# A change to a kernel

A Trainium2 kernel in Tile. Each change is traced through the code before it is run; then its result is given, and at the end why.

## The inputs

From the reference program:

~~~python
D_MODEL = 1024
BATCH = 1
SEQ = 256
DEPTH = 2
MEM_LEN = 256
LRU_WIDTH = D_MODEL // 2
LRU_BLOCKS = 8
LRU_BLOCK_DIM = LRU_WIDTH // LRU_BLOCKS
LRU_CONV = 4
LRU_C = 8.0
NSA_HEADS = 8
NSA_KV_HEADS = 2
HEAD_DIM = 64
CMP_LEN = 32
CMP_STRIDE = 16
CMP_HIDDEN = 128
SEL_BLOCK = 64
SEL_TOP = 16
WINDOW = 512
NSA_QBLOCK = 64
ROPE_THETA = 500000.0
ROT_DIM = HEAD_DIM // 4
SC_WIDTH = D_MODEL
SC_CONV = 3
XA_HEADS = 4
XA_HEAD_DIM = D_MODEL // XA_HEADS
N_GROUPS = 4
EXPERTS_PER_GROUP = 4
N_EXPERTS = N_GROUPS * EXPERTS_PER_GROUP
TOP_K = 2
D_EXPERT = D_MODEL // 2
EPS = 1e-6
NEG = -1e30
FORCE = 1e9
N_EVEN = (DEPTH + 1) // 2
N_ODD = DEPTH // 2
MIX_WIDTH = LRU_WIDTH + NSA_HEADS * HEAD_DIM
EVEN_SPLITS = (LRU_WIDTH, LRU_WIDTH, NSA_HEADS * HEAD_DIM) + (NSA_KV_HEADS * HEAD_DIM,) * 6 + (NSA_HEADS * 3,)
EVEN_PROJ = int(sum(EVEN_SPLITS))
EVEN_OFFSETS = tuple(int(o) for o in np.cumsum(EVEN_SPLITS)[:-1])
kernel_name = 'hybrid_rglru_nsa_shortconv_hmoe'
~~~

The reference program's inputs, by name, type and shape:

~~~text
x: float32 [1, 256, 1024]
mem: float32 [1, 256, 1024]
positions: int32 [1, 256]
norm_mix: float32 [2, 1024]
norm_xattn: float32 [2, 1024]
norm_mem: float32 [2, 1024]
norm_ffn: float32 [2, 1024]
norm_final: float32 [1024]
even_w_in: float32 [1, 1024, 2328]
even_w_out: float32 [1, 1024, 1024]
lru_conv_w: float32 [1, 4, 512]
lru_conv_b: float32 [1, 512]
lru_w_r: float32 [1, 8, 64, 64]
lru_b_r: float32 [1, 512]
lru_w_i: float32 [1, 8, 64, 64]
lru_b_i: float32 [1, 512]
lru_lambda: float32 [1, 512]
nsa_cmp_pos_k: float32 [1, 32, 64]
nsa_cmp_w1_k: float32 [1, 2048, 128]
nsa_cmp_w2_k: float32 [1, 128, 64]
nsa_cmp_pos_v: float32 [1, 32, 64]
nsa_cmp_w1_v: float32 [1, 2048, 128]
nsa_cmp_w2_v: float32 [1, 128, 64]
odd_w_in: float32 [1, 1024, 3072]
odd_conv_w: float32 [1, 3, 1024]
odd_w_out: float32 [1, 1024, 1024]
xa_wq: float32 [2, 1024, 1024]
xa_wk: float32 [2, 1024, 1024]
xa_wv: float32 [2, 1024, 1024]
xa_wo: float32 [2, 1024, 1024]
moe_w_group: float32 [2, 1024, 4]
moe_b_group: float32 [2, 4]
moe_w_expert: float32 [2, 1024, 16]
moe_b_expert: float32 [2, 16]
moe_w_gate: float32 [2, 16, 1024, 512]
moe_w_up: float32 [2, 16, 1024, 512]
moe_w_down: float32 [2, 16, 512, 1024]
~~~

## The kernel

This version passes the check below. Parts that the changes do not touch are left out, as marked.

~~~python
from contextlib import ExitStack, nullcontext
import numpy as np
import concourse.bass as bass
import concourse.tile as tile
from concourse import mybir
from concourse._compat import with_exitstack
F32 = mybir.dt.float32
F32R = mybir.dt.float32r
BF16 = mybir.dt.bfloat16
I32 = mybir.dt.int32
AF = mybir.ActivationFunctionType
ALU = mybir.AluOpType
AX = mybir.AxisListType
PSUM = bass.MemoryType.PSUM
D = 1024
T = 256
TT = 2
J = 8
NEG = -1e30
EPS = 1e-6
NE = 16
DE = 512
CAP = 64
NX = 7
C_GELU = 0.7978845608028654
A_GELU = 0.044715
def bits(v, n):
    m, e = np.frexp(v)
    return float(np.ldexp(np.floor(np.ldexp(m, n)), int(e) - n))
def pieces(v, n, count):
    out = []
    for _ in range(count - 1):
        p = bits(v, n)
        out.append(p)
        v -= p
    out.append(float(np.float32(v)))
    return out
TWO_PI = pieces(6.283185307179586476925286766559, 10, 5)
INV_FREQ = [float(v) for v in (500000.0 ** (-np.arange(8) / 8.0)).astype(np.float32)]
@with_exitstack
def hybrid_trunk_kernel(ctx: ExitStack, tc: tile.TileContext, x, mem, positions, norm_mix, norm_xattn,
# ... lines 42 to 47 left out
    V, S, P, G = nc.vector, nc.scalar, nc.tensor, nc.gpsimd
    const = ctx.enter_context(tc.tile_pool(name="const", bufs=1))
    act8 = ctx.enter_context(tc.tile_pool(name="act8", bufs=4))
    kvp = ctx.enter_context(tc.tile_pool(name="kvp", bufs=1))
    spl = ctx.enter_context(tc.tile_pool(name="spl", bufs=3))
    sm = ctx.enter_context(tc.tile_pool(name="sm", bufs=2))
    wpool = ctx.enter_context(tc.tile_pool(name="wpool", bufs=6))
    psum = {t: ctx.enter_context(tc.tile_pool(name="ps" + t, bufs=n, space=PSUM))
            for t, n in (("A", 3), ("B", 2), ("C", 2), ("O", 1))}
    mctx = ExitStack()
    mix = mctx.enter_context(tc.tile_pool(name="mix", bufs=1))
    def bank(tag, name="ps"):
        return psum[tag].tile([128, 512], F32, tag=tag, name=name + tag)
    def busy(w, src, n):
        ps = bank("O", "busy")
        for _ in range(n):
            P.matmul(ps[:, 0:src.free_size()], w, src, start=True, stop=True)
    def b8(name, dt=F32):
        return act8.tile([128, 2048], dt, tag="b8", name=name)
    def x8(shape, name, dt=F32):
        return extra.tile(shape, dt, tag="x", name=name)
    def first(n=4000):
        return tc.high_priority(offset=n)
    ones_b = const.tile([128, 128], BF16, name="ones_b")
    V.memset(ones_b, 1.0)
    busy(ones_b, ones_b[:, None, :].to_broadcast([128, 4, 128]), 16)
    h = const.tile([128, TT, D], F32, name="h")
    for tt in range(TT):
        nc.sync.dma_start(h[:, tt, :], x[0, tt * 128:(tt + 1) * 128, :])
    jp = mix.tile([128, 128], I32, name="jp")
    G.iota(jp, pattern=[[1, 128]], base=0, channel_multiplier=-1)
    ident = const.tile([128, 128], F32, name="ident")
    V.tensor_scalar(ident, jp, 0.0, None, op0=ALU.is_equal)
    ident_b = mix.tile([128, 128], BF16, name="ident_b")
    V.tensor_copy(ident_b, ident)
    caus_b = mix.tile([128, 128], BF16, name="caus_b")
    V.tensor_scalar(caus_b, jp, 0.0, NEG, op0=ALU.is_gt, op1=ALU.mult)
    upper_b = const.tile([128, 128], BF16, name="upper_b")
    V.tensor_scalar(upper_b, jp, 0.0, None, op0=ALU.is_gt)
    iota64 = const.tile([128, CAP], F32, name="iota64")
    G.iota(iota64, pattern=[[1, CAP]], base=1, channel_multiplier=0, allow_small_or_imprecise_dtypes=True)
    earlier = const.tile([128, 4, 4], F32, name="earlier")
    G.iota(earlier, pattern=[[1, 4], [-1, 4]], base=0, channel_multiplier=0, allow_small_or_imprecise_dtypes=True)
    V.tensor_scalar(earlier, earlier, 0.0, None, op0=ALU.is_gt)
    cm_i = mix.tile([128, TT, 15], F32, name="cm_i")
    G.iota(cm_i, pattern=[[128, TT], [-16, 15]], base=-31, channel_multiplier=1,
           allow_small_or_imprecise_dtypes=True)
    cm01 = mix.tile([128, TT, 15], F32, name="cm01")
    V.tensor_scalar(cm01, cm_i, 0.0, None, op0=ALU.is_ge)
    cmneg = mix.tile([128, TT, 15], F32, name="cmneg")
    V.tensor_scalar(cmneg, cm_i, 0.0, NEG, op0=ALU.is_lt, op1=ALU.mult)
    two_id = const.tile([128, 20], F32, name="two_id")
    V.tensor_add(two_id, ident[:, 0:20], ident[:, 64:84])
    mhalf = const.tile([128, 2], F32, name="mhalf")
    V.memset(mhalf, -0.5)
    gains = {}
    def load_gain(nm, src, l):
        t = const.tile([128, J], F32, name=f"{nm}{l}")
        nc.sync.dma_start(t, src[l].rearrange("(p j) -> p j", j=J))
        gains[nm, l] = t
    rows = mix.tile([88, 128], F32, name="rows")
# ... lines 109 to 122 left out
    def load_router(l):
        t = const.tile([128, J, 20], F32, name=f"wr{l}")
        nc.sync.dma_start(t[:, :, 0:4], moe_w_group[l].rearrange("(p j) e -> p j e", j=J))
        nc.sync.dma_start(t[:, :, 4:20], moe_w_expert[l].rearrange("(p j) e -> p j e", j=J))
        wr.append(t)
        b = const.tile([128, 20], F32, name=f"rb{l}")
        nc.sync.dma_start(b[:, 0:4], moe_b_group[l:l + 1, :].broadcast_to([128, 4]))
        nc.sync.dma_start(b[:, 4:20], moe_b_expert[l:l + 1, :].broadcast_to([128, 16]))
        rb.append(b)
        G.tensor_mul(t, t, gains["ffn", l][:, :, None].to_broadcast([128, J, 20]))
    def square_sum(src, acc, eng):
        junk = (sm if eng == "S" else mix).tile([128, 512], BF16, name="junk" + eng, tag="junk" + eng, bufs=1)
        if eng == "S":
            S.activation(junk, src, AF.Square, accum_out=acc)
        else:
            V.scalar_tensor_tensor(junk, src, 1.0, src, op0=ALU.mult, op1=ALU.mult, accum_out=acc)
    def sumsq(src, engs="SV"):
        ss = sm.tile([128, 2, TT], F32, name="ss")
        for tt in range(TT):
            for half in range(2):
                square_sum(src[:, tt, half * 512:(half + 1) * 512], ss[:, half, tt:tt + 1], engs[half])
        return ss
    ss_of_h = []
    def h_add(tt, half, ps, ss=None):
        hs = h[:, tt, half * 512:(half + 1) * 512]
        V.tensor_add(hs, hs, ps)
        if ss is not None:
            square_sum(hs, ss[:, half, tt:tt + 1], "S")
    def new_ss():
        ss = sm.tile([128, 2, TT], F32, name="ss2")
        ss_of_h.append(ss)
        return ss
    def rstd_of(ss):
        ms = sm.tile([128, TT], F32, name="ms")
        V.tensor_add(ms, ss[:, 0, :], ss[:, 1, :])
        V.tensor_scalar(ms, ms, 1.0 / D, EPS, op0=ALU.mult, op1=ALU.add)
        rs = sm.tile([128, TT], F32, name="rs")
        G.tensor_tensor(rs, ms, mhalf, op=ALU.pow)
        return rs
    def norm_T(src, ss, g, name, xs, tags="BC"):
        rs = rstd_of(ss)
        V.tensor_scalar(xs[:, 0, :], src[:, 0, :], rs[:, 0:1], None, op0=ALU.mult)
# ... lines 165 to 179 left out
    def wtile(shape, name="w"):
        return wpool.tile(shape, F32, tag="w", name=name)
    def load_cols(w2d, c0, n, jlo, jn):
        t = wtile([128, jn, n])
        nc.sync.dma_start(t, w2d.rearrange("(p j) n -> p j n", j=J)[:, jlo:jlo + jn, c0:c0 + n])
        return t
    def load_blk(w2d, c0, n, klo, kn):
        t = wtile([128, kn, n])
        nc.sync.dma_start(t, w2d.rearrange("(k p) n -> p k n", p=128)[:, klo:klo + kn, c0:c0 + n])
        return t
    def split(t):
        a, n = t.shape[1], t.shape[2]
        hi = spl.tile([128, a, n], F32R, tag="hi", name="hi")
        lo = spl.tile([128, a, n], F32R, tag="lo", name="lo")
        S.copy(hi, t)
        V.tensor_sub(lo, t, hi.bitcast(F32))
        return hi, lo
    def unit_splits(t):
        n = t.shape[2]
        per = 1024 // n
        out = []
        for s0 in range(0, t.shape[1], per):
            hi, lo = split(t[:, s0:s0 + per, :])
            out += [(hi[:, jj], lo[:, jj]) for jj in range(per)]
        return out
    def proj_T(loads, xh, xl, ps):
        for load, k0 in loads:
            parts = unit_splits(load())
            for tt in range(TT):
                sl = slice(tt * 128, (tt + 1) * 128)
                for jj, (hi, lo) in enumerate(parts):
                    k = k0 + jj
                    P.matmul(ps[tt], xh[:, k, sl], hi, start=(k == 0), stop=False)
                    P.matmul(ps[tt], xh[:, k, sl], lo, start=False, stop=False)
                    P.matmul(ps[tt], xl[:, k, sl], hi, start=False, stop=(k == J - 1))
            yield
    def proj_F(loads, xh, xl, ps):
        for load, k0 in loads:
# ... lines 218 to 237 left out
            yield
    def col_loads(w2d, c0, n=512):
        if n == 256:
            return [(lambda: load_cols(w2d, c0, n, 0, 8), 0)]
        return [(lambda j0=j0: load_cols(w2d, c0, n, j0, 4), j0) for j0 in (0, 4)]
    def blk_loads(w2d, c0):
        return [(lambda k0=k0: load_blk(w2d, c0, 512, k0, 4), k0) for k0 in (0, 4)]
    def gen_F(w2d, c0, n, xh, xl, use):
        ps = [bank("A", "F").rearrange("p (f t) -> p f t", f=2) for _ in range(n // 256)]
        for last, _ in enumerate(proj_F(col_loads(w2d, c0, n), xh, xl, ps)):
            if last == (0 if n == 256 else 1):
                for i, b in enumerate(ps):
                    use(i, b)
            yield
    def gen_T(loads, xh, xl, use):
        ps = [bank("A", "T") for _ in range(TT)]
        for last, _ in enumerate(proj_T(loads, xh, xl, ps)):
            if last == 1:
                for tt in range(TT):
                    use(tt, ps[tt])
            yield
    def run(gen, n=10 ** 6):
        for _ in range(n):
            if next(gen, 0) == 0:
                return
    kv_tiles = {}
    def gen_kv(l):
        m = kvp.tile([128, 2048], F32, tag="VM", name=f"mem{l}").rearrange("p (t d) -> p t d", t=TT)
        for tt in range(TT):
# ... lines 267 to 269 left out
        KT = kvp.tile([128, J, T], F32, tag="KT", name="KT")
        for half in range(2):
            def use(i, b):
                S.copy(KT[:, half * 4 + 2 * i:half * 4 + 2 * i + 2, :], b)
            yield from gen_F(xa_wk[l], half * 512, 512, mh, ml, use)
        VM = kvp.tile([128, TT, D], F32, tag="VM", name="VM")
        kv_tiles[l] = KT, VM
        for half in range(2):
            def use(tt, b):
                S.copy(VM[:, tt, half * 512:(half + 1) * 512], b)
            yield from gen_T(col_loads(xa_wv[l], half * 512), mh, ml, use)
    def out_proj(loads_of, xh, xl):
        ss = new_ss()
        for half in range(2):
            def use(tt, b):
                h_add(tt, half, b, ss)
            run(gen_T(loads_of(half), xh, xl, use))
    def cross_attn(l, kv, n_before, n_mid):
# ... lines 288 to 292 left out
            def use(i, b):
                S.copy(qT[:, half * 4 + 2 * i:half * 4 + 2 * i + 2, :], b)
            run(gen_F(xa_wq[l], half * 512, 512, xh, xl, use))
        run(kv, n_mid)
        KT, VM = kv_tiles[l]
        Pt = x8([128, TT, 4, T], "Pt")
        PT = x8([128, 2, 4, T], "PT")
        scale = 1.0 / 16.0
        units = [(tt, hp) for tt in range(TT) for hp in range(2)]
        sco = {}
        def score(u):
            tt, hp = units[u]
            s = sco[u] = bank("B", "s").rearrange("p (h m) -> p h m", h=2)
            for hh in range(2):
                hd = 2 * hp + hh
                for k in range(2):
                    P.matmul(s[:, hh, :], qT[:, 2 * hd + k, tt * 128:(tt + 1) * 128], KT[:, 2 * hd + k, :],
                             start=(k == 0), stop=(k == 1))
        with first():
            score(0)
            score(1)
            for u, (tt, hp) in enumerate(units):
                s = sco.pop(u)
                mx = sm.tile([128, 2], F32, name="xmx")
                V.tensor_reduce(mx, s, axis=AX.X, op=ALU.max)
                nm = sm.tile([128, 2], F32, name="xnm")
                V.tensor_scalar(nm, mx, -scale, None, op0=ALU.mult)
                su = sm.tile([128, 2], F32, name="xsu")
# ... lines 321 to 323 left out
                rc = sm.tile([128, 2], F32, name="xrc")
# ... lines 325 to 347 left out
    def route(mp, l, hT, rs, between):
        lg_ps = bank("C", "lg")[:, 0:T]
        lgT = mp.tile([128, T], F32, name="lgT", tag="s2", bufs=3)
# ... lines 351 to 360 left out
        for tt in range(TT):
            P.matmul(lp[:, tt, :], lgT[:, tt * 128:(tt + 1) * 128], two_id, start=True, stop=True)
        busy(ident, lgT, 8)
        def small(name, *shape):
            return sm.tile([128] + list(shape), F32, name=name, bufs=1)
        NG = 5 * TT
        lo = small("lo", NG, 4)
        for tt in range(TT):
# ... lines 369 to 371 left out
        scratch = mp.tile([128, 512], F32, name="scratch", tag="s2", bufs=3)
        above, ties = (scratch[:, i * 160:(i + 1) * 160].rearrange("p (g e f) -> p g e f", e=4, f=4) for i in (0, 1))
        V.tensor_tensor(ties, a, b, op=ALU.is_equal)
        V.tensor_mul(ties, ties, earlier[:, None, :, :].to_broadcast([128, NG, 4, 4]))
        V.tensor_tensor(above, a, b, op=ALU.is_gt)
        V.tensor_add(above, above, ties)
        rank = small("rank", NG, 4)
        V.tensor_reduce(rank, above, axis=AX.X, op=ALU.add)
        one, s12 = small("one", NG, 4), small("s12", NG, 4)
        V.tensor_scalar(one, rank, 0.0, None, op0=ALU.is_equal)
        V.tensor_scalar(s12, rank, 1.0, None, op0=ALU.is_le)
        def experts(x):
            return x.rearrange("p (t g) e -> p t g e", t=TT)[:, :, 1:5, :]
        def group_of(x):
            return x.rearrange("p (t g) e -> p t g e", t=TT)[:, :, 0, :]
        shape = [128, TT, 4, 4]
        gsel = group_of(one)[:, :, :, None].to_broadcast(shape)
        selb = sm.tile([128, TT, NE], BF16, name="selb", bufs=1)
# ... lines 390 to 396 left out
        posm = small("posm", TT, NE)
        V.scalar_tensor_tensor(posm, cps[:, 0:2, :], 1.0, selb, op0=ALU.add, op1=ALU.mult)
        m1, m2 = small("m1", NG), small("m2", NG)
        V.tensor_reduce(m1, lo, axis=AX.X, op=ALU.max)
# ... lines 401 to 407 left out
        V.tensor_reduce(m2, second, axis=AX.X, op=ALU.add)
        gs = small("gs", TT)
        V.tensor_reduce(gs, gx, axis=AX.X, op=ALU.add)
# ... lines 411 to 414 left out
        V.tensor_scalar(wa, m2, 1.0, None, op0=ALU.add)
# ... lines 416 to 422 left out
        G.tensor_add(two, two, first_w)
        gate = small("gate", TT, NE)
        G.tensor_tensor(gate.rearrange("p t (g e) -> p t g e", g=4), experts(two), gsel, op=ALU.mult)
        cmax = small("cmax", 1)
        V.tensor_reduce(cmax, cps[:, 2, :], axis=AX.X, op=ALU.max)
        over = sm.tile([128, 1], I32, name="over", bufs=1)
        V.tensor_scalar(over, cmax, float(-CAP), None, op0=ALU.add)
        return gate, posm, over
    def dispatch(mp, l, xs, gate, posm, e0, n):
        Pm = mp.tile([128, TT, n, CAP], F32R, name="Pm", tag="s2", bufs=3)
        PG = mp.tile([128, TT, n, CAP], F32, name="PG", tag="s2", bufs=3)
        for tt in range(TT):
            V.tensor_tensor(Pm[:, tt], iota64[:, None, :].to_broadcast([128, n, CAP]),
                            posm[:, tt, e0:e0 + n, None].to_broadcast([128, n, CAP]), op=ALU.is_equal)
            G.tensor_tensor(PG[:, tt], Pm[:, tt].bitcast(F32),
                            gate[:, tt, e0:e0 + n, None].to_broadcast([128, n, CAP]), op=ALU.mult)
        N = n * CAP
        Xg = [mp.tile([128, J, 128], F32, name="XgT", tag="XgT", bufs=2) for _ in range(n // 2)]
        per = 512 // N
        def gather(lo, hi):
            for j0 in range(lo, hi, per):
                ps = bank("B", "g").rearrange("p (j s) -> p j s", j=per)
                for jj in range(per):
                    i = 0
                    for tt in range(TT):
                        for part in xs:
                            P.matmul(ps[:, jj, :], part[:, tt, :, j0 + jj],
                                     Pm[:, tt].rearrange("p e s -> p (e s)"), start=(i == 0), stop=(i == 3))
                            i += 1
                for jj in range(per):
                    j = j0 + jj
                    for pi in range(n // 2):
                        src, g = ps[:, jj, pi * 128:(pi + 1) * 128], gains["ffn", l][:, j:j + 1]
                        if j % 2:
                            S.activation(Xg[pi][:, j, :], src, AF.Copy, scale=g)
                        else:
                            V.tensor_scalar(Xg[pi][:, j, :], src, g, None, op0=ALU.mult)
        pairs = [[X] for X in Xg]
        def rest():
            gather(J // 2, J)
            for pi in range(n // 2):
                PT = mp.tile([128, T], F32R, name="PT", bufs=2)
                gsl = mp.tile([128, 1], F32, name="gsl", bufs=3)
                pj = sm.tile([128, T], BF16, name="pj", tag="junkS", bufs=1)
                ptp = bank("C", "pt")[:, 0:T]
                for tt in range(TT):
                    P.transpose(ptp[:, tt * 128:(tt + 1) * 128],
                                PG[:, tt, 2 * pi:2 * pi + 2, :].rearrange("p e s -> p (e s)"), ident)
                V.tensor_scalar(PT, ptp, 0.0, None, op0=ALU.is_gt)
                S.activation(pj, ptp, AF.Copy, accum_out=gsl)
                pairs[pi] += [PT, gsl]
        gather(0, J // 2)
        return pairs, rest
    DOWN = [(0, D, 0, 2), (0, D, 2, 2)]
    DOWN_LAST = [(0, 512, 0, 4), (512, 512, 0, 2), (512, 512, 2, 2)]
    DOWN_ROWS = [(c0, 512, j, 1) for c0 in (0, 512) for j in range(4)]
    def pair_chunks(l, e0, step, down):
        for w3 in (moe_w_gate[l], moe_w_up[l]):
            for j0 in range(0, J, step):
                for i in range(2):
                    yield [step, DE], w3[e0 + i].rearrange("(p j) f -> p j f", j=J)[:, j0:j0 + step, :]
        w3 = [moe_w_down[l][e0 + i].rearrange("(p j) n -> p j n", j=4) for i in range(2)]
        for c0, cn, j0, jn in down:
            for i in range(2):
                yield [jn, cn], w3[i][:, j0:j0 + jn, c0:c0 + cn]
    class Stream:
        def __init__(self, chunks, ring):
            self.chunks, self.ring, self.n, self.ready = chunks, ring, 0, []
            for _ in ring:
                self.load()
        def load(self):
            c = next(self.chunks, None)
            if c is None:
                return
# ... lines 497 to 501 left out
            for i, (pool, tag) in enumerate(slot):
                t = pool.tile([128, n, cols], F32, tag=tag, name="we")
# ... lines 504 to 506 left out
        def take(self, n):
            out, self.ready = self.ready[:n], self.ready[n:]
            return out
        def used(self, n):
            for _ in range(n):
                self.load()
    class Direct:
        def __init__(self, chunks, pool):
            self.chunks, self.pool = chunks, pool
        def take(self, n):
            t = self.pool.tile([128, n, 1, 512], F32, tag="XgT", name="wov", bufs=2)
            for i in range(n):
                nc.sync.dma_start(t[:, i], next(self.chunks)[1])
            return [[t[:, i, 0, :]] for i in range(n)]
        def used(self, n):
            pass
    def expert_pair(mp, stream, pair, step, cuts, ss=None, rest=None):
        XgT = pair[0]
        acc = {}
        for nm in "gu":
            acc[nm] = bank("A", "e" + nm)
            for j0 in range(0, J, step):
                with first() if rest else nullcontext():
                    ws = stream.take(2)
                    for jj in range(step):
                        j = j0 + jj
                        for i in range(2):
                            P.matmul(acc[nm][i * 64:(i + 1) * 64, :], XgT[:, j, i * 64:(i + 1) * 64], ws[i][jj],
                                     start=(j == 0), stop=(j == J - 1))
                    stream.used(2)
                    if rest:
                        rest()
                        rest = None
        PT, gsl = pair[1:]
        hs = mp.tile([128, DE], F32, name="hs", tag="s2", bufs=3)
        S.activation(hs, acc["g"], AF.Tanh, scale=0.5)
        V.scalar_tensor_tensor(hs, hs, 1.0, acc["g"], op0=ALU.add, op1=ALU.mult)
        V.scalar_tensor_tensor(hs, hs, 0.5, acc["u"], op0=ALU.mult, op1=ALU.mult)
        hp = bank("C", "h").rearrange("p (j s) -> p j s", j=4)
        h4 = hs.rearrange("p (f j) -> p f j", j=4)
        for j in range(4):
            P.transpose(hp[:, j, :], h4[:, :, j], ident)
        hT = mp.tile([128, 4, 128], F32, name="hT", tag="s2", bufs=3)
        S.copy(hT, hp)
        py = [bank("A", "ey"), bank("O", "ey")]
        def down(nh, j, i, w):
            P.matmul(py[nh][i * 64:(i + 1) * 64, :], hT[:, j, i * 64:(i + 1) * 64], w,
                     start=(j == 0), stop=(j == 3))
        def back(nh):
            yh = mp.tile([128, 512], F32R, name="yh", tag="s2", bufs=3)
            yl = mp.tile([128, 512], F32R, name="yl", tag="s2", bufs=3)
            S.activation(yh, py[nh], AF.Copy, scale=gsl)
            V.scalar_tensor_tensor(yl, py[nh], gsl, yh.bitcast(F32), op0=ALU.mult, op1=ALU.subtract)
            for tt in range(TT):
                po = bank("B", "po")
                ts_ = slice(tt * 128, (tt + 1) * 128)
                P.matmul(po, PT[:, ts_], yh, start=True, stop=False)
                P.matmul(po, PT[:, ts_], yl, start=False, stop=True)
                h_add(tt, nh, po, ss)
        for c0, cn, j0, jn in cuts:
            ws = stream.take(2)
            halves = range(c0 // 512, (c0 + cn) // 512)
            for jj in range(jn):
                for nh in halves:
                    for i in range(2):
                        down(nh, j0 + jj, i, ws[i][jj][:, nh * 512 - c0:nh * 512 - c0 + 512])
            stream.used(2)
            if j0 + jn == 4:
                for nh in halves:
                    back(nh)
    def moe(l, ring, fill=None, n_fill=0):
        with ExitStack() as mctx:
            mp = mctx.enter_context(tc.tile_pool(name=f"moe{l}", bufs=1, reuse_waits="tile"))
            if fill is not None:
                run(fill, n_fill)
            stream = Stream((c for e in range(0, NE, 2) for c in pair_chunks(l, e, 4, DOWN_LAST if e == NE - 2 else DOWN)), ring)
            with first():
                rs = rstd_of(ss_of_h[-1])
                hT = [mp.tile([128, J // 2, T], F32, name="hTr", tag="XgT", bufs=2) for _ in range(2)]
                s4 = h.rearrange("p t (a j) -> p t a j", j=J)
                for jp2 in range(J // 2):
                    ps = bank("BC"[jp2 % 2], "n").rearrange("p (j t) -> p j t", j=2)
                    for jj in range(2):
                        for tt in range(TT):
                            P.transpose(ps[:, jj, tt * 128:(tt + 1) * 128], s4[:, tt, :, 2 * jp2 + jj], ident)
                    (S.copy if jp2 % 2 else V.tensor_copy)(hT[jp2 // 2][:, jp2 % 2 * 2:jp2 % 2 * 2 + 2, :], ps)
                xsh = b8("xsh", F32R).rearrange("p (t d) -> p t d", t=TT)
                xsl = b8("xsl", F32R).rearrange("p (t d) -> p t d", t=TT)
                V.tensor_scalar(xsh[:, 0, :], h[:, 0, :], rs[:, 0:1], None, op0=ALU.mult)
                S.activation(xsh[:, 1, :], h[:, 1, :], AF.Copy, scale=rs[:, 1:2])
                def low_part():
                    V.scalar_tensor_tensor(xsl[:, 0, :], h[:, 0, :], rs[:, 0:1], xsh[:, 0, :].bitcast(F32),
                                           op0=ALU.mult, op1=ALU.subtract)
                    for c in (slice(0, 512), slice(512, D)):
                        t = mp.tile([128, 512], F32, name="xt", tag="s2", bufs=3)
                        S.activation(t, h[:, 1, c], AF.Copy, scale=rs[:, 1:2])
                        G.tensor_sub(xsl[:, 1, c], t, xsh[:, 1, c].bitcast(F32))
                xs = [t.rearrange("p t (a j) -> p t a j", j=J) for t in (xsh, xsl)]
                gate, posm, over = route(mp, l, hT, rs, low_part)
                posm2 = sm.tile([128, TT, NE], F32, name="posm2", bufs=1)
                G.tensor_copy(posm2, posm)
            for q in range(4):
                if q == 3:
                    n_over = nc.values_load(over[0:1, 0:1])
                    with tc.If(n_over > 0):
                        with tc.For_i(0, 3, 1):
                            V.tensor_scalar(posm2, posm2, float(-CAP), None, op0=ALU.add)
                            rest = Direct((c for e in range(0, NE, 2) for c in pair_chunks(l, e, 1, DOWN_ROWS)), mp)
                            for e in range(0, NE, 2):
                                pairs, last_part = dispatch(mp, l, xs, gate, posm2, e, 2)
                                last_part()
                                expert_pair(mp, rest, pairs[0], 1, DOWN_ROWS)
                with first(4000 if q == 0 else 1000):
                    pairs, last_part = dispatch(mp, l, xs, gate, posm, 4 * q, 4)
                    if q:
                        last_part()
                for pi, pair in enumerate(pairs):
                    last = q == 3 and pi == 1
                    expert_pair(mp, stream, pair, 4, DOWN_LAST if last else DOWN, new_ss() if last else None,
                                last_part if q == pi == 0 else None)
    def even_mixer(kv_fill):
        w = even_w_in[0]
        load_gain("mix", norm_mix, 0)
        xh, xl = norm_T(h, sumsq(h), gains["mix", 0], "x", kvp.tile([128, TT, D], F32, tag="KT", name="xs"))
        Xp = mix.tile([128, 2, 2, 128], F32, name="Xp")
        def use_kc(i, ps):
            for kv in range(2):
                for g in range(2):
                    for par in range(2):
                        (V.tensor_copy if par else S.copy)(Xp[par * 64:(par + 1) * 64, kv, g, :],
                                                           ps[g * 64:(g + 1) * 64, kv, par::2])
        run(gen_F(w, 1536, 256, xh, xl, use_kc))
        wgl = mix.tile([128, J, 24], F32, name="wgl")
        nc.sync.dma_start(wgl, w.rearrange("(p j) n -> p j n", j=J)[:, :, 2304:2328])
        load_rows()
        pos_i = mix.tile([128, TT], I32, name="pos_i")
        nc.sync.dma_start(pos_i, positions[0].rearrange("(t p) -> p t", p=128))
        w2 = {}
        for nm, src in (("k", nsa_cmp_w2_k), ("v", nsa_cmp_w2_v)):
            t = mix.tile([128, 64], F32, name=f"w2{nm}")
            nc.sync.dma_start(t, src[0])
            w2[nm] = t
        kv_tm = mix.tile([128, TT, 512], F32, name="kv_tm")
        run(gen_T(col_loads(w, 1792), xh, xl, lambda tt, b: S.copy(kv_tm[:, tt, :], b)))
        glh = mix.tile([128, J, 24], F32R, name="glh")
        gll = mix.tile([128, J, 24], F32R, name="gll")
# ... lines 653 to 659 left out
        glT = mix.tile([24, T], F32, name="glT")
# ... lines 661 to 671 left out
        pf = mix.tile([128, TT], F32, name="pf", bufs=1)
        V.tensor_copy(pf, pos_i)
        def t16(name):
            return mix.tile([128, TT, 8], F32, name=name, bufs=1)
# ... lines 676 to 680 left out
        def rint(o, i, sc):
            V.tensor_scalar(o, i, sc, magic, op0=ALU.mult, op1=ALU.add)
            V.tensor_scalar(o, o, -magic, None, op0=ALU.add)
# ... lines 684 to 686 left out
        def red(kk, f):
            V.scalar_tensor_tensor(r, kk, -f, r, op0=ALU.mult, op1=ALU.add)
# ... lines 689 to 703 left out
        V.tensor_tensor(kt, kt, r, op=ALU.max)
        V.tensor_scalar(kt, kt, -1.0, 1.5707963267948966, op0=ALU.mult, op1=ALU.add)
        S.activation(cs, kt, AF.Sin)
        q_tm = mix.tile([128, TT, 512], F32, name="q_tm", tag="qtm")
        def use_q(tt, b):
            S.copy(q_tm[:, tt, :].rearrange("p (hh g d) -> p g hh d", g=2, hh=4),
                   b.rearrange("p (g hh d) -> p g hh d", g=2, hh=4))
        run(gen_T(col_loads(w, 1024), xh, xl, use_q))
        kcT = mix.tile([128, 15], F32, name="kcT")
        vc = mix.tile([15, 2, 64], F32, name="vc")
        for kv in range(2):
            Xq = mix.tile([128, 16, 2, 15], F32, name="Xq", tag="Pu", bufs=2)
# ... lines 716 to 725 left out
            hcT = mix.tile([128, 30], F32, name="hcT")
            t1 = mix.tile([128, 30], F32, name="ht1")
# ... lines 728 to 745 left out
        qr = mix.tile([128, TT, 512], F32, name="qr", tag="qr")
        G.tensor_copy(qr.rearrange("p t (h d) -> p (t h) d", d=64)[:, :, 16:],
                      q_tm.rearrange("p t (h d) -> p (t h) d", d=64)[:, :, 16:])
        rt = [mix.tile([128, 8, 8], F32, name=f"rt{i}", bufs=1) for i in range(4)]
        def rope(srcs, dsts, tt, n):
            a, b = srcs
            shp = [128, n, 8]
            c_b = cs[:, tt, None, :].to_broadcast(shp)
            s_b = sn[:, tt, None, :].to_broadcast(shp)
            tl = [t[:, 0:n, :] for t in rt]
            V.tensor_mul(tl[0], a, c_b)
            V.tensor_mul(tl[1], b, s_b)
            V.tensor_mul(tl[2], b, c_b)
            V.tensor_mul(tl[3], a, s_b)
            V.tensor_sub(dsts[0], tl[0], tl[1])
            V.tensor_add(dsts[1], tl[2], tl[3])
        qnT = mix.tile([128, 4, T], F32, name="qnT")
        qrT = mix.tile([128, 4, T], F32, name="qrT")
        kT = mix.tile([128, 2, T], F32, name="kT")
        for tt in range(TT):
# ... lines 766 to 781 left out
        gates = mix.tile([128, TT, 8, 3], F32, name="gates")
        gp = bank("C", "tp")[:, 0:48]
        for tt in range(TT):
            P.transpose(gp[:, tt * 24:(tt + 1) * 24], glT[:, tt * 128:(tt + 1) * 128], ident[0:24, 0:24])
        gates2 = gates.rearrange("p t h b -> p (t h b)")
        S.activation(gates2, gp, AF.Tanh, scale=0.5)
        V.tensor_scalar(gates2, gates2, 0.5, 0.5, op0=ALU.mult, op1=ALU.add)
        xlr = mix.tile([128, 4, T + 3], F32, name="xlr", tag="xlr")
# ... lines 790 to 792 left out
        on = mix.tile([128, 4, T], F32, name="on")
        for tt in range(TT):
            ts_ = slice(tt * 128, (tt + 1) * 128)
            O4 = bank("O", "O").rearrange("p (h t) -> p h t", h=4)
            Pc = mix.tile([128, 2, 4, 15], F32, name="Pc")
# ... lines 798 to 804 left out
            mx = mix.tile([128, 8], F32, name="cmx", bufs=2)
# ... lines 806 to 808 left out
            su = mix.tile([128, 8], F32, name="csu", bufs=2)
# ... lines 810 to 814 left out
            for g in range(2):
# ... lines 816 to 818 left out
                PcT = mix.tile([15, 4, 128], F32, name="PcT", tag="PTu", bufs=2)
# ... lines 820 to 822 left out
            N = 128 * (tt + 1)
            units = [(br, h0) for br in range(2) for h0 in range(0, 4, nh)]
            for ui, (br, h0) in enumerate(units):
                Pu = mix.tile([128, 2, nh, N], F32, name="Pu", tag="Pu", bufs=2)
# ... lines 827 to 835 left out
                mx = mix.tile([128, 2, nh], F32, name="smx", tag="smx", bufs=2)
                for g in range(2):
                    V.tensor_reduce(mx[:, g, :], ss[g], axis=AX.X, op=ALU.max)
                nm = mix.tile([128, 2, nh], F32, name="snm", tag="snm", bufs=2)
                V.tensor_scalar(nm, mx, -sc, None, op0=ALU.mult)
                su = mix.tile([128, 2, nh], F32, name="ssu", tag="ssu", bufs=2)
# ... lines 842 to 848 left out
                for g in range(2):
# ... lines 850 to 854 left out
                    PT = mix.tile([128, tt + 1, nh, 128], F32, name="PTu", tag="PTu", bufs=2)
# ... lines 856 to 862 left out
        def t4(name):
            return mix.tile([128, 4], F32, name=name, bufs=1)
        ax, y, z, z2, pl, sp2 = (t4(n) for n in ("spa", "spy", "spz", "spz2", "spp", "sp2"))
        V.tensor_scalar(ax, lam, -1.0, None, op0=ALU.mult)
        V.tensor_tensor(y, ax, lam, op=ALU.min)
        ee = t4("spe")
        V.memset(ee, 2.718281828459045)
        G.tensor_tensor(y, ee, y, op=ALU.pow)
        V.tensor_scalar(z, y, 2.0, None, op0=ALU.add)
# ... lines 872 to 879 left out
        V.tensor_scalar(ax, ax, 0.0, None, op0=ALU.max)
        V.scalar_tensor_tensor(sp2, z, 2.0, ax, op0=ALU.mult, op1=ALU.add)
        V.tensor_scalar(sp2, sp2, 2.0, None, op0=ALU.mult)
        hb = mix.tile([128, 8], F32, name="hb", bufs=1)
        V.tensor_scalar(hb, RT[:, 20:28], 0.5, None, op0=ALU.mult)
        bd = {}
        for nm, src in (("r", lru_w_r), ("i", lru_w_i)):
            t = mix.tile([128, 4, 128], F32, name=f"bd{nm}")
# ... lines 888 to 892 left out
        gel = mix.tile([128, 4, T], F32, name="gel")
        run(gen_F(w, 512, 512, xh, xl, lambda i, b: S.copy(gel[:, 2 * i:2 * i + 2, :], b)))
        xc = mix.tile([128, 4, T], F32, name="xc", tag="qr")
        tr = mix.tile([128, 4, T], F32, name="tr")
        ti = mix.tile([128, 4, T], F32, name="ti")
        rc = mix.tile([128, 4, T], F32, name="rc", tag="qtm")
        tg = mix.tile([128, 4, T], F32, name="tg", tag="xlr")
# ... lines 900 to 904 left out
        for b in range(4):
            ps = bank("A", "lg").rearrange("p (f t) -> p f t", f=2)
            for i, nm in enumerate("ri"):
                P.matmul(ps[:, i, :], bd[nm][:, b, :], xc[:, b, :], start=True, stop=True)
            for i, dst in enumerate((tr, ti)):
                S.activation(dst[:, b, :], ps[:, i, :], AF.Tanh, bias=hb[:, 4 * i + b:4 * i + b + 1], scale=0.5)
            S.activation(tr[:, b, :], tr[:, b, :], AF.Tanh, bias=sp2[:, b:b + 1], scale=sp2[:, b:b + 1])
            G.tensor_scalar(rc[:, b, :], tr[:, b, :], 1.0, None, op0=ALU.add)
            V.reciprocal(rc[:, b, :], rc[:, b, :])
            G.tensor_mul(tr[:, b, :], tr[:, b, :], rc[:, b, :])
            G.tensor_mul(rc[:, b, :], rc[:, b, :], tr[:, b, :])
            V.scalar_tensor_tensor(ti[:, b, :], ti[:, b, :], 1.0, xc[:, b, :], op0=ALU.add, op1=ALU.mult)
            G.tensor_scalar(tr[:, b, :], tr[:, b, :], -2.0, 1.0, op0=ALU.mult, op1=ALU.add)
        S.activation(tg, gel, AF.Square)
        G.tensor_scalar(tg, tg, A_GELU, 1.0, op0=ALU.mult, op1=ALU.add)
        G.tensor_mul(tg, tg, gel)
        S.activation(tg, tg, AF.Tanh, scale=C_GELU)
        G.tensor_scalar(tg, tg, 1.0, None, op0=ALU.add)
        G.tensor_mul(tg, tg, gel)
        run(kv_fill, 2)
        S.activation(rc, rc, AF.Sqrt)
        yh = b8("yh", F32R).rearrange("p (f t) -> p f t", f=J)
        yl = b8("yl", F32R).rearrange("p (f t) -> p f t", f=J)
        for b in range(4):
            V.tensor_mul(ti[:, b, :], ti[:, b, :], rc[:, b, :])
            V.tensor_tensor_scan(xc[:, b, :], tr[:, b, :], ti[:, b, :], 0.0, op0=ALU.mult, op1=ALU.add)
            V.scalar_tensor_tensor(xc[:, b, :], xc[:, b, :], 0.5, tg[:, b, :], op0=ALU.mult, op1=ALU.mult)
            S.copy(yh[:, b, :], xc[:, b, :])
# ... lines 933 to 936 left out
        def loads(half):
            c0 = half * 512
            def attn_rows():
                b = wtile([128, 4, 512])
                for g in range(2):
                    nc.sync.dma_start(b[g * 64:(g + 1) * 64], even_w_out[0, 512 + g * 256:768 + g * 256, c0:c0 + 512]
                                      .rearrange("(k d) n -> d k n", d=64))
                return b
            return [(lambda: load_blk(even_w_out[0], c0, 512, 0, 4), 0), (attn_rows, 4)]
# ... lines 946 to 969 left out
            def use_b(i, ps):
                y2 = yc[:, 2 * i:2 * i + 2, :]
                fs = slice(4 * half + 2 * i, 4 * half + 2 * i + 2)
                V.tensor_mul(y2, y2, ps)
                S.copy(yh[:, fs, :], y2)
                V.tensor_sub(yl[:, fs, :], y2, yh[:, fs, :].bitcast(F32))
            run(gen_F(w, c0, 512, xh, xl, use_b))
        out_proj(lambda half: blk_loads(odd_w_out[0], half * 512), yh, yl)
    RT = const.tile([128, 88], F32, name="RT")
# ... lines 979 to 981 left out
    extra = ctx.enter_context(tc.tile_pool(name="extra", bufs=NX, reuse_waits="tile"))
    load_gain("xat", norm_xattn, 0)
    load_gain("ffn", norm_ffn, 0)
    load_router(0)
    cross_attn(0, kv0, 2, 2)
    x, b = [[(extra, "x")]], [[(act8, "b8")]]
    ring = (x * (NX - 3) + b + [[(kvp, "KT")]] + x * 2 + [[(kvp, "VM")]] + x + b + [[(wpool, "w")]] * 6
            + [[(spl, "hi"), (spl, "lo")]] * 3)
    moe(0, ring)
    load_gain("mem", norm_mem, 1)
    kv1 = gen_kv(1)
    load_gain("mix", norm_mix, 1)
    load_gain("xat", norm_xattn, 1)
    load_gain("ffn", norm_ffn, 1)
    load_router(1)
    odd_mixer(kv1, 1)
    cross_attn(1, kv1, 4, 4)
    moe(1, ring)
    with first():
        gf = extra.tile([128, D], F32, name="gf", tag="x")
        nc.sync.dma_start(gf, norm_final.rearrange("(a d) -> a d", a=1).broadcast_to([128, D]))
    hg = [spl.tile([128, D], F32, name="hg", tag=t) for t in ("hi", "lo")]
    quarters = [(half, tt, slice(half * 512, (half + 1) * 512)) for half in range(2) for tt in range(TT)]
    for n, (half, tt, sl) in enumerate(quarters):
        (V if n == 3 else G).tensor_mul(hg[tt][:, sl], h[:, tt, sl], gf[:, sl])
    rs = rstd_of(ss_of_h[-1])
    for half, tt, sl in quarters:
# ... lines 1009 to 1013 left out
_INS = ['x', 'mem', 'positions', 'norm_mix', 'norm_xattn', 'norm_mem', 'norm_ffn', 'norm_final', 'even_w_in',
# ... lines 1015 to 1018 left out
_OUTS = [((1, 256, 1024), 'float32')]
def kernel(**inputs):
# ... lines 1021 to 1024 left out
    for name in _INS:
        a = np.ascontiguousarray(inputs[name])
        arrays[f"in_{name}_dram"] = a
        args.append(nc.dram_tensor(f"in_{name}_dram", a.shape, mybir.dt.from_np(a.dtype), kind="ExternalInput").ap())
    for i, (shape, dtype) in enumerate(_OUTS):
        dt = mybir.dt.from_np(np.dtype(dtype))
        args.append(nc.dram_tensor(f"out_{i}_dram", shape, dt, kind="ExternalOutput").ap())
# ... lines 1032 to 1036 left out
~~~

## The check

Each version is built for the chip and then run in the instruction-level simulator with its race detector on. The run must end, and the outputs must be finite and agree with the reference within bounds. A version can fail by a data race, a semaphore race, a deadlock, NaN or inf, wrong values, a read of memory that it has not written, or a refusal by the build. The simulator fills memory that was never written with NaN and refuses most reads of bytes that still belong to an earlier tile. Tile gives a tile its slot at its first write; tiles of one tag take their slots in the order in which the code first writes them, while other ready work may be reordered; a deadlock over slots is found when the kernel is built. The race detector takes semaphore waits and drains, with what follows from them, as order. Queue order serves between TensorE's matmuls and transposes, except in the row-tile case below; on another engine it does not order a compute instruction's write after an earlier compute instruction's read, whatever the distance. It also counts as data races, when nothing orders them, two engines on one PSUM bank and 32-partition quadrant, reads included; two matmuls from different row tiles of one tiling mode into one bank and quadrant; and two Pool instructions in which different Q7 cores both read or both write the same 16 partitions, the cores being counted from each operand's start partition. A wait on an engine's compute instruction covers its earlier compute instructions. Most reads of SBUF or PSUM bytes last written under another tensor's name are refused, padding included.

## Change 1, to the kernel above

~~~diff
--- before.py
+++ after.py
@@ -7,6 +7,7 @@
 F32 = mybir.dt.float32
 F32R = mybir.dt.float32r
 BF16 = mybir.dt.bfloat16
+F16 = mybir.dt.float16
 I32 = mybir.dt.int32
 AF = mybir.ActivationFunctionType
 ALU = mybir.AluOpType
@@ -22,6 +23,7 @@
 DE = 512
 CAP = 64
 NX = 7
+SCALE = 1024.0
 C_GELU = 0.7978845608028654
 A_GELU = 0.044715
 def bits(v, n):
@@ -129,7 +131,9 @@
         nc.sync.dma_start(b[:, 0:4], moe_b_group[l:l + 1, :].broadcast_to([128, 4]))
         nc.sync.dma_start(b[:, 4:20], moe_b_expert[l:l + 1, :].broadcast_to([128, 16]))
         rb.append(b)
-        G.tensor_mul(t, t, gains["ffn", l][:, :, None].to_broadcast([128, J, 20]))
+        g = gains["ffn", l]
+        G.tensor_mul(t, t, g[:, :, None].to_broadcast([128, J, 20]))
+        G.tensor_scalar(g, g, 1.0 / SCALE, None, op0=ALU.mult)
     def square_sum(src, acc, eng):
         junk = (sm if eng == "S" else mix).tile([128, 512], BF16, name="junk" + eng, tag="junk" + eng, bufs=1)
         if eng == "S":
@@ -429,12 +433,12 @@
         V.tensor_scalar(over, cmax, float(-CAP), None, op0=ALU.add)
         return gate, posm, over
     def dispatch(mp, l, xs, gate, posm, e0, n):
-        Pm = mp.tile([128, TT, n, CAP], F32R, name="Pm", tag="s2", bufs=3)
+        Pm = mp.tile([128, TT, n, CAP], F16, name="Pm", tag="s2", bufs=3)
         PG = mp.tile([128, TT, n, CAP], F32, name="PG", tag="s2", bufs=3)
         for tt in range(TT):
             V.tensor_tensor(Pm[:, tt], iota64[:, None, :].to_broadcast([128, n, CAP]),
                             posm[:, tt, e0:e0 + n, None].to_broadcast([128, n, CAP]), op=ALU.is_equal)
-            G.tensor_tensor(PG[:, tt], Pm[:, tt].bitcast(F32),
+            G.tensor_tensor(PG[:, tt], Pm[:, tt],
                             gate[:, tt, e0:e0 + n, None].to_broadcast([128, n, CAP]), op=ALU.mult)
         N = n * CAP
         Xg = [mp.tile([128, J, 128], F32, name="XgT", tag="XgT", bufs=2) for _ in range(n // 2)]
@@ -477,14 +481,23 @@
     DOWN_LAST = [(0, 512, 0, 4), (512, 512, 0, 2), (512, 512, 2, 2)]
     DOWN_ROWS = [(c0, 512, j, 1) for c0 in (0, 512) for j in range(4)]
     def pair_chunks(l, e0, step, down):
+        parts = []
         for w3 in (moe_w_gate[l], moe_w_up[l]):
-            for j0 in range(0, J, step):
-                for i in range(2):
-                    yield [step, DE], w3[e0 + i].rearrange("(p j) f -> p j f", j=J)[:, j0:j0 + step, :]
+            parts.append([([step, DE], w3[e0 + i].rearrange("(p j) f -> p j f", j=J)[:, j0:j0 + step, :])
+                          for j0 in range(0, J, step) for i in range(2)])
         w3 = [moe_w_down[l][e0 + i].rearrange("(p j) n -> p j n", j=4) for i in range(2)]
-        for c0, cn, j0, jn in down:
-            for i in range(2):
-                yield [jn, cn], w3[i][:, j0:j0 + jn, c0:c0 + cn]
+        parts.append([([jn, cn], w3[i][:, j0:j0 + jn, c0:c0 + cn]) for c0, cn, j0, jn in down for i in range(2)])
+        return parts
+    def chunks_in_turn(l):
+        for e in range(0, NE, 2):
+            yield from sum(pair_chunks(l, e, 1, DOWN_ROWS), [])
+    def chunks_ahead(l):
+        down = []
+        for e in range(0, NE, 2):
+            gate, up, next_down = pair_chunks(l, e, 4, DOWN_LAST if e == NE - 2 else DOWN)
+            yield from gate + down + up
+            down = next_down
+        yield from down
     class Stream:
         def __init__(self, chunks, ring):
             self.chunks, self.ring, self.n, self.ready = chunks, ring, 0, []
@@ -537,17 +550,21 @@
                     if rest:
                         rest()
                         rest = None
+                if nm == "g" and j0 + step in (J // 2, J):
+                    yield
         PT, gsl = pair[1:]
         hs = mp.tile([128, DE], F32, name="hs", tag="s2", bufs=3)
         S.activation(hs, acc["g"], AF.Tanh, scale=0.5)
         V.scalar_tensor_tensor(hs, hs, 1.0, acc["g"], op0=ALU.add, op1=ALU.mult)
         V.scalar_tensor_tensor(hs, hs, 0.5, acc["u"], op0=ALU.mult, op1=ALU.mult)
+        yield
         hp = bank("C", "h").rearrange("p (j s) -> p j s", j=4)
         h4 = hs.rearrange("p (f j) -> p f j", j=4)
         for j in range(4):
             P.transpose(hp[:, j, :], h4[:, :, j], ident)
         hT = mp.tile([128, 4, 128], F32, name="hT", tag="s2", bufs=3)
         S.copy(hT, hp)
+        yield
         py = [bank("A", "ey"), bank("O", "ey")]
         def down(nh, j, i, w):
             P.matmul(py[nh][i * 64:(i + 1) * 64, :], hT[:, j, i * 64:(i + 1) * 64], w,
@@ -579,7 +596,7 @@
             mp = mctx.enter_context(tc.tile_pool(name=f"moe{l}", bufs=1, reuse_waits="tile"))
             if fill is not None:
                 run(fill, n_fill)
-            stream = Stream((c for e in range(0, NE, 2) for c in pair_chunks(l, e, 4, DOWN_LAST if e == NE - 2 else DOWN)), ring)
+            stream = Stream(chunks_ahead(l), ring)
             with first():
                 rs = rstd_of(ss_of_h[-1])
                 hT = [mp.tile([128, J // 2, T], F32, name="hTr", tag="XgT", bufs=2) for _ in range(2)]
@@ -590,40 +607,57 @@
                         for tt in range(TT):
                             P.transpose(ps[:, jj, tt * 128:(tt + 1) * 128], s4[:, tt, :, 2 * jp2 + jj], ident)
                     (S.copy if jp2 % 2 else V.tensor_copy)(hT[jp2 // 2][:, jp2 % 2 * 2:jp2 % 2 * 2 + 2, :], ps)
-                xsh = b8("xsh", F32R).rearrange("p (t d) -> p t d", t=TT)
-                xsl = b8("xsl", F32R).rearrange("p (t d) -> p t d", t=TT)
-                V.tensor_scalar(xsh[:, 0, :], h[:, 0, :], rs[:, 0:1], None, op0=ALU.mult)
-                S.activation(xsh[:, 1, :], h[:, 1, :], AF.Copy, scale=rs[:, 1:2])
+                xsb = act8.tile([128, 2, TT, D], F16, tag="b8", name="xs")
+                xsh, xsl = xsb[:, 0], xsb[:, 1]
+                rsx = sm.tile([128, TT], F32, name="rsx")
+                V.tensor_scalar(rsx, rs, SCALE, None, op0=ALU.mult)
+                V.tensor_scalar(xsh[:, 0, :], h[:, 0, :], rsx[:, 0:1], None, op0=ALU.mult)
+                S.activation(xsh[:, 1, :], h[:, 1, :], AF.Copy, scale=rsx[:, 1:2])
                 def low_part():
-                    V.scalar_tensor_tensor(xsl[:, 0, :], h[:, 0, :], rs[:, 0:1], xsh[:, 0, :].bitcast(F32),
+                    V.scalar_tensor_tensor(xsl[:, 0, :], h[:, 0, :], rsx[:, 0:1], xsh[:, 0, :],
                                            op0=ALU.mult, op1=ALU.subtract)
                     for c in (slice(0, 512), slice(512, D)):
                         t = mp.tile([128, 512], F32, name="xt", tag="s2", bufs=3)
-                        S.activation(t, h[:, 1, c], AF.Copy, scale=rs[:, 1:2])
-                        G.tensor_sub(xsl[:, 1, c], t, xsh[:, 1, c].bitcast(F32))
-                xs = [t.rearrange("p t (a j) -> p t a j", j=J) for t in (xsh, xsl)]
+                        S.activation(t, h[:, 1, c], AF.Copy, scale=rsx[:, 1:2])
+                        G.tensor_sub(xsl[:, 1, c], t, xsh[:, 1, c])
+                xs = [xsb[:, i].rearrange("p t (a j) -> p t a j", j=J) for i in range(2)]
                 gate, posm, over = route(mp, l, hT, rs, low_part)
                 posm2 = sm.tile([128, TT, NE], F32, name="posm2", bufs=1)
                 G.tensor_copy(posm2, posm)
-            for q in range(4):
-                if q == 3:
-                    n_over = nc.values_load(over[0:1, 0:1])
-                    with tc.If(n_over > 0):
-                        with tc.For_i(0, 3, 1):
-                            V.tensor_scalar(posm2, posm2, float(-CAP), None, op0=ALU.add)
-                            rest = Direct((c for e in range(0, NE, 2) for c in pair_chunks(l, e, 1, DOWN_ROWS)), mp)
-                            for e in range(0, NE, 2):
-                                pairs, last_part = dispatch(mp, l, xs, gate, posm2, e, 2)
-                                last_part()
-                                expert_pair(mp, rest, pairs[0], 1, DOWN_ROWS)
-                with first(4000 if q == 0 else 1000):
-                    pairs, last_part = dispatch(mp, l, xs, gate, posm, 4 * q, 4)
-                    if q:
-                        last_part()
-                for pi, pair in enumerate(pairs):
-                    last = q == 3 and pi == 1
-                    expert_pair(mp, stream, pair, 4, DOWN_LAST if last else DOWN, new_ss() if last else None,
-                                last_part if q == pi == 0 else None)
+            def overflow():
+                n_over = nc.values_load(over[0:1, 0:1])
+                with tc.If(n_over > 0):
+                    with tc.For_i(0, 3, 1):
+                        V.tensor_scalar(posm2, posm2, float(-CAP), None, op0=ALU.add)
+                        rest = Direct(chunks_in_turn(l), mp)
+                        for e in range(0, NE, 2):
+                            pairs, last_part = dispatch(mp, l, xs, gate, posm2, e, 2)
+                            last_part()
+                            run(expert_pair(mp, rest, pairs[0], 1, DOWN_ROWS))
+            def experts():
+                for q in range(4):
+                    with first(4000 if q == 0 else 1000):
+                        pairs, last_part = dispatch(mp, l, xs, gate, posm, 4 * q, 4)
+                        if q:
+                            last_part()
+                    for pi, pair in enumerate(pairs):
+                        last = q == 3 and pi == 1
+                        yield expert_pair(mp, stream, pair, 4, DOWN_LAST if last else DOWN, new_ss() if last else None,
+                                          last_part if q == pi == 0 else None)
+            pairs = experts()
+            cur = next(pairs)
+            run(cur, 3)
+            for n in range(1, NE // 2):
+                if n == 6:
+                    overflow()
+                nxt = next(pairs)
+                run(nxt, 1)
+                run(cur, 1)
+                run(nxt, 1)
+                run(cur)
+                run(nxt, 1)
+                cur = nxt
+            run(cur)
     def even_mixer(kv_fill):
         w = even_w_in[0]
         load_gain("mix", norm_mix, 0)
@@ -880,6 +914,8 @@
         V.tensor_scalar(ax, ax, 0.0, None, op0=ALU.max)
         V.scalar_tensor_tensor(sp2, z, 2.0, ax, op0=ALU.mult, op1=ALU.add)
         V.tensor_scalar(sp2, sp2, 2.0, None, op0=ALU.mult)
+        sp4 = t4("sp4")
+        V.tensor_scalar(sp4, sp2, -2.0, None, op0=ALU.mult)
         hb = mix.tile([128, 8], F32, name="hb", bufs=1)
         V.tensor_scalar(hb, RT[:, 20:28], 0.5, None, op0=ALU.mult)
         bd = {}
@@ -908,13 +944,11 @@
                 P.matmul(ps[:, i, :], bd[nm][:, b, :], xc[:, b, :], start=True, stop=True)
             for i, dst in enumerate((tr, ti)):
                 S.activation(dst[:, b, :], ps[:, i, :], AF.Tanh, bias=hb[:, 4 * i + b:4 * i + b + 1], scale=0.5)
-            S.activation(tr[:, b, :], tr[:, b, :], AF.Tanh, bias=sp2[:, b:b + 1], scale=sp2[:, b:b + 1])
-            G.tensor_scalar(rc[:, b, :], tr[:, b, :], 1.0, None, op0=ALU.add)
-            V.reciprocal(rc[:, b, :], rc[:, b, :])
-            G.tensor_mul(tr[:, b, :], tr[:, b, :], rc[:, b, :])
-            G.tensor_mul(rc[:, b, :], rc[:, b, :], tr[:, b, :])
+            S.activation(rc[:, b, :], tr[:, b, :], AF.Tanh, bias=sp2[:, b:b + 1], scale=sp2[:, b:b + 1])
+            S.activation(tr[:, b, :], tr[:, b, :], AF.Exp, bias=sp4[:, b:b + 1], scale=sp4[:, b:b + 1])
             V.scalar_tensor_tensor(ti[:, b, :], ti[:, b, :], 1.0, xc[:, b, :], op0=ALU.add, op1=ALU.mult)
-            G.tensor_scalar(tr[:, b, :], tr[:, b, :], -2.0, 1.0, op0=ALU.mult, op1=ALU.add)
+            for _ in range(2):
+                V.scalar_tensor_tensor(rc[:, b, :], tr[:, b, :], 1.0, rc[:, b, :], op0=ALU.add, op1=ALU.mult)
         S.activation(tg, gel, AF.Square)
         G.tensor_scalar(tg, tg, A_GELU, 1.0, op0=ALU.mult, op1=ALU.add)
         G.tensor_mul(tg, tg, gel)
@@ -922,7 +956,7 @@
         G.tensor_scalar(tg, tg, 1.0, None, op0=ALU.add)
         G.tensor_mul(tg, tg, gel)
         run(kv_fill, 2)
-        S.activation(rc, rc, AF.Sqrt)
+        S.activation(rc, rc, AF.Sqrt, scale=0.25)
         yh = b8("yh", F32R).rearrange("p (f t) -> p f t", f=J)
         yl = b8("yl", F32R).rearrange("p (f t) -> p f t", f=J)
         for b in range(4):
@@ -985,7 +1019,7 @@
     load_router(0)
     cross_attn(0, kv0, 2, 2)
     x, b = [[(extra, "x")]], [[(act8, "b8")]]
-    ring = (x * (NX - 3) + b + [[(kvp, "KT")]] + x * 2 + [[(kvp, "VM")]] + x + b + [[(wpool, "w")]] * 6
+    ring = (x * (NX - 3) + b + [[(kvp, "KT")]] + x * 2 + [[(kvp, "VM")]] + x + b * 2 + [[(wpool, "w")]] * 6
             + [[(spl, "hi"), (spl, "lo")]] * 3)
     moe(0, ring)
     load_gain("mem", norm_mem, 1)
~~~

### Trace

1. Hunks in order.
- `F16` and `SCALE = 1024.0` are added.
- `load_router` scales `gains["ffn", l]` in place by 1/SCALE on GpSimd.
- `Pm` (tag s2) becomes F16, and its bitcast goes.
- `pair_chunks` returns lists. `chunks_ahead` orders the stream gate(e), down(e-2), up(e).
- `expert_pair` becomes a generator. It yields after gate j0=0, after gate j0=4, after `hs`, and after `hT`. Banks A (3), B (2), C (2), O (1); tags s2 (3), XgT (2).
- `xsh`/`xsl` merge into one F16 tile `xsb` (tag b8), scaled by `rsx`.
- The q loop becomes an interleave of `cur` and `nxt`, with `overflow()` at n == 6.
- The LRU gains `sp4`, an Exp, new `rc` arithmetic and a Sqrt with scale 0.25.
- The ring takes `b * 2` in its second place.

2. Scaling. `xsb` holds h·rs·1024. An RMS-normalised value is at most √1024 = 32, so the bound is 32768, under the fp16 maximum 65504. The gather multiplies by `gains["ffn", l][:, j:j + 1]`, now g/1024, so `Xg` keeps its scale. The router weights are multiplied by g before g is scaled, a read then a write on a tracked tile. Both gather operands are now F16, and `Pm` holds only 0 and 1. The hi plus lo pair carries about 22 bits. `xsb` is 2·2·1024·2 = 8192 bytes, equal to a b8 slot. It frees one of 4 b8 slots, and the ring holds 3 plus `xsb` 1 = 4.

3. LRU algebra. Let u = sp2·(tr+1) and t = tanh u. The old code gave a = 1 − 2t/(1+t) = e^(−2u) and rc = √(t/(1+t)²). The new code gives a = exp(sp4·tr + sp4) = e^(−2u), and rc = √(0.25·t·(1+a)²). Since 1+a = 2/(1+t), this equals √(t/(1+t)²). The Tanh into `rc` reads `tr` before the Exp overwrites it, and Tile orders that pair. The values agree.

4. Stream order. Per n the code takes 2 chunks for gate j0=0 of `nxt`, none for the `cur` transposes, 2 for gate j0=4, then the down chunks of `cur`, then 4 up chunks of `nxt`. That matches `gate + down + up`. The last `run(cur)` takes the 6 chunks of `DOWN_LAST` from `yield from down`. Most of `Stream.load` is left out.

5. Bank A in steady state. With pair p−1 as `cur`, g(p−1) and u(p−1) are released once `hs` is complete. Then g(p), ey(p−1) and u(p) are written in that order: 3 live, within `("A", 3)`. u(p) can also wait for `back`, which comes earlier in the code.

6. Tag s2 across a dispatch, n = 2. hs(1) is live from the end of n = 1. `next(pairs)` runs dispatch(q=1), which writes `Pm` and `PG`: 3 live. Both are read out inside dispatch (`gather`, then the transposes in `rest`), with no need for another s2 slot. `Xg` needs 2 XgT slots, and pairs 0 and 1 finished their up matmuls by the end of n = 1. Then `hT` takes a freed slot, hs(1) frees after its transposes, and `yh`, `yl` take the other two. For the second half, `hT` is already free because all down matmuls of `DOWN` precede `back`. No cycle forms at n = 2 or n = 4. `PT` has bufs=2 and needs its own look.

7. Tag PT, bufs=2, at n = 2. PT(0) and PT(1) were written in the q = 0 `rest`. PT(0) was last read in `back` of pair 0 during n = 1, so it is free. PT(1) is read in `back` of pair 1, which the code now issues in `run(cur)` after dispatch(q=1). That dispatch writes PT(2) into the free slot. PT(3) must wait for PT(1)'s release.

8. Can pair 1's `back` finish while `V.tensor_scalar(PT, ptp, ...)` for PT(3) is pending? It needs `hp` in bank C. The two `ptp` tiles take both C slots, but ptp(2) frees once PT(2) and gsl(2) are written. For gsl (bufs=3), gsl(1), gsl(2) and gsl(3) fit. `PG` frees once the TensorE transposes into ptp(3) are done, and these do not need PT(3). `hp` then takes the slot of ptp(2), and the `hT`, `yh`, `yl`, A, O and B tiles follow. With ready work reordered, `back` of pair 1 completes and PT(3) proceeds while ptp(3) holds one C slot. `pj` on junkS is short-lived. The next `hp`, for pair 2, also finds a slot. This suspicion closes, though only through reordering within one block.

9. Overflow at n = 6. On entry to `tc.If`, pair 5 is `cur` and has run 3 steps. hs(5), PT(5) and gsl(5) are live, and their readers are issued after the If. PT(4) is free. The If body is scheduled as a unit, so these slots stay held throughout it. In the old code the If came after pair 5 had finished, with all these slots free.

10. Slots inside the If body, s2 with 2 left.
- `Pm` and `PG` take 2, and both free within dispatch.
- `hs` takes 1 and `hT` takes the second; `hs` frees after the transposes. `hT` stays and one slot is free.
- `DOWN_ROWS` runs c0 = 0 with j = 0..3, and at j0 + jn == 4 calls `back(0)`. Then c0 = 512 follows and reads `hT` again.
- `back(0)` writes `yh` into the free slot. `yl` needs a third slot, and its write reads `yh`, so `yh` cannot free first.

11. Can `hT` free before `yl` through reordering? That needs the c0 = 512 down matmuls into `py[1]` (bank O, free). They need `wov` tiles on tag XgT (bufs=2), written after the c0 = 0 ones. `Xg` was released after the up matmuls, and each `wov` frees after its two matmuls. None of these depend on `back(0)`, so they can run ahead, `hT` frees, and `yl` gets its slot. Next, `back(1)` waits for yh and yl of half 0 to free after the `po` matmuls, which works. The accumulation groups in `py[0]` and `py[1]` sit in different banks.

12. PT inside the If has 1 slot. PT(e+2) waits for `back` of pair e. The next dispatch's `Pm` and `PG` come after `yl` in s2 write order, so they cannot take slots early. gsl has 2 slots. The body fits.

13. Values around the If. The body adds into `h` by `h_add`, and the gathers read `xsb`, which `h` updates do not change. Pair 5's later adds commute with them. In `moe`, `new_ss()` is used only by pair 7, whose `back` runs last, in the final `run(cur)`, so the sums of squares see the final `h`. Ring tiles preloaded by the stream stayed live across the If before too, and the body writes no tile of their tags.

14. Weighing. The arithmetic, dtypes and chunk order hold. Two slot shortages appear, PT(3) at n = 2, 4, 6 and `yl` inside the If with hs(5) held. Each is resolved by independent ready work running ahead, and neither closes a cycle in the printed lines. The riskiest new access is the write of `yl` in the overflow body. It is released by the c0 = 512 `down` matmuls, which depend only on `wov` and `hT`. The forecast is a pass, with a build-time slot deadlock as the main remaining risk.

Verdict before the run: it passes the check (chance of passing: 62 in 100).

### Result

The version deadlocked.

~~~text
DeadlockException: Deadlock detected!
Tile Pm_3615 (needed by I-3601, BassTileConditionalBlock from kernel.py::629) is waiting for a slot of tag 's2' of pool 'moe0' (bufs=3); only 1 of that tag's slots is held (by hs_3590), but this control-flow block can't start until as many are free as its body uses.
Tile we_5428 (needed by I-5429, InstDMACopy from kernel.py::517) is waiting for a slot of tag 'KT' of pool 'kvp' (bufs=1); all of that tag's slots are held by we_3396.
Tile we_5430 (needed by I-5431, InstDMACopy from kernel.py::517) is waiting for a slot of tag 'x' of pool 'extra' (bufs=7); all of that tag's slots are held by we_3408, we_3410, we_3422, we_3539, we_3574, we_3576, we_3586.
Tile we_5449 (needed by I-5450, InstDMACopy from kernel.py::517) is waiting for a slot of tag 'VM' of pool 'kvp' (bufs=1); all of that tag's slots are held by we_3420.
Tile we_5463 (needed by I-5464, InstDMACopy from kernel.py::517) is waiting for a slot of tag 'b8' of pool 'act8' (bufs=4); all of that tag's slots are held by we_3457, we_3459, we_3588, xs_2639.
Tile we_5475 (needed by I-5476, InstDMACopy from kernel.py::517) is waiting for a slot of tag 'w' of pool 'wpool' (bufs=6); all of that tag's slots are held by we_3469, we_3471, we_3486, we_3488, we_3505, we_3507.
If the tiles on a line above must be live at the same time, raise bufs= for their tag or give some of them another tag.
  line 1066, in kernel: with tile.TileContext(nc) as tc:
~~~

## Trying a fix

The message's first line says that the conditional block needs every slot its body uses free before it starts: all 3 of tag s2, while hs_3590 holds 1. At n == 6, `overflow()` is issued when `cur`, pair 5, has yielded after writing `hs`; its transposes come only in the later `run(cur, 1)`. The block waits for `hs`, whose readers follow the block. PT and gsl of pair 5 are held likewise, against body tags of 2 and 3. The other lines are stream loads queued behind tiles whose readers also lie past the block. The change's interleave set this off. Pair 5 must finish before `overflow()`, and because `take` is in stream order, its down chunks must precede gate(6). More s2 slots would leave PT and gsl held.

~~~diff
--- before.py
+++ after.py
@@ -496,4 +496,7 @@
         for e in range(0, NE, 2):
             gate, up, next_down = pair_chunks(l, e, 4, DOWN_LAST if e == NE - 2 else DOWN)
+            if e == 12:
+                yield from down
+                down = []
             yield from gate + down + up
             down = next_down
@@ -650,4 +653,5 @@
             for n in range(1, NE // 2):
                 if n == 6:
+                    run(cur)
                     overflow()
                 nxt = next(pairs)
~~~

Pair 5 now runs out before the block, so s2, PT, gsl and XgT are all free, as in the passing kernel. At e == 12 the stream gives down(5), gate(6), up(6), which is the order of the takes; later `run(cur)` calls on the finished generator do nothing. No tile or space is added. The message reached n == 6, so dispatches at n = 2 and 4 scheduled. What remains is a further slot deadlock past the block, or a value or race fault that the deadlock hid. Chance of passing: 85 in 100.

The patched version passed the check.

The run confirms that finishing pair 5 before `overflow()`, with its down chunks ahead of gate(6), lets the block start and keeps takes and chunks matched; the patched version was not run on a chip. The patch cures the fault for the check. It gives up one overlap, pair 5's end with pair 6's gate matmuls. Both layers share `moe`. That PT and gsl alone would have blocked it was not tested.

## Why change 1 failed

The deciding rule is the one in the message: for each tag whose tiles in the body are all first written there, as with s2, a control-flow block starts only when the tag has as many free slots as its body uses, so reordering inside the block cannot make up for a slot held at its entry. Before the change the `tc.If` stood at `q == 3`, after `expert_pair` had run to its end for pair 5, with none of that pair's tiles waiting for a reader behind it.

On a chip. The build stops while the instructions are being ordered, so no program exists and nothing reaches a chip.

The trace in hindsight. Step 9 holds: it had the facts, and steps 10 and 11 closed them wrongly. Step 9 saw hs(5) held across the If, and step 10 counted "s2 with 2 left" and found that `yl` needs a third slot. Step 11 then argued that the c0 = 512 matmuls "can run ahead, `hT` frees, and `yl` gets its slot". It assumed that the block may start with part of the tag held and be fitted by reordering inside. The count of 3 wanted against 2 free, beside the original placement after pair 5 had finished, called for a deadlock forecast. Step 12's "The body fits" and step 14 inherit the error. The PT shortage of steps 7 and 8 still stands in the patched version at n = 2 and n = 4, outside the If, and builds there.

To carry over. When a change leaves a control-flow block between a tile's first write and its last use, whether the block or the code around it moved, list the tiles written before the block and still used after it but not in it, and check for each tag that `bufs` minus those tiles still covers the slots the body uses, without counting on reordering inside the block.
